# A change to a kernel

A Trainium2 kernel in Tile. Each change is traced through the code before it is run; then its result is given, and at the end why.

## The inputs

From the reference program:

~~~python
D_MODEL = 1024
BATCH = 1
SEQ = 2048
DEPTH = 2
DEC_BATCH = 1
DEC_SEQ = 64
PAST_LEN = 256
CHUNK = 64
HEAD_DIM = 64
N_HEADS_A = 16
N_KV_A = 2
WINDOW_A = 128
PAST_CHUNKS_A = WINDOW_A // CHUNK
N_HEADS_B = 16
PAST_CHUNKS_B = 8
REL_CLIP_B = 128
T5_BUCKETS = 32
T5_MAX_DIST = 128
WIDTH_A = N_HEADS_A * HEAD_DIM
WIDTH_B = N_HEADS_B * HEAD_DIM
IN_A = 2 * WIDTH_A + 2 * N_KV_A * HEAD_DIM
IN_B = 2 * WIDTH_B + 2 * N_HEADS_B * HEAD_DIM
EPS = 1e-6
NEG_INF = -1e30
kernel_name = 'hybrid_streaming_swa_sink_chunkband_step'
_drawn_inputs = setup_inputs
def setup_inputs(seed: int = 0) -> dict:
    key = jax.random.key(seed)
    ks = jax.random.split(key, 20)
    f32 = jnp.float32
    la = min(WINDOW_A, PAST_LEN)
    lb = min(PAST_CHUNKS_B * CHUNK, PAST_LEN)
    nrm = lambda k, shape, s=1.0: (jax.random.normal(k, shape, f32) * s).astype(f32)
    return {
        'x_prompt': nrm(ks[0], (BATCH, SEQ, D_MODEL)),
        'x_sample': nrm(ks[1], (DEC_BATCH, DEC_SEQ, D_MODEL)),
        'cache_k_a': nrm(ks[2], (DEC_BATCH, la, N_KV_A, HEAD_DIM)),
        'cache_v_a': nrm(ks[3], (DEC_BATCH, la, N_KV_A, HEAD_DIM)),
        'cache_k_b': nrm(ks[4], (DEC_BATCH, lb, N_HEADS_B, HEAD_DIM)),
        'cache_v_b': nrm(ks[5], (DEC_BATCH, lb, N_HEADS_B, HEAD_DIM)),
        't5_table': nrm(ks[6], (T5_BUCKETS, N_HEADS_A), 0.3),
        'norm_a': 1.0 + nrm(ks[7], (D_MODEL,), 0.02),
        'w_in_a': nrm(ks[8], (D_MODEL, IN_A), D_MODEL ** -0.5),
        'q_norm_a': 1.0 + nrm(ks[9], (HEAD_DIM,), 0.02),
        'k_norm_a': 1.0 + nrm(ks[10], (HEAD_DIM,), 0.02),
        'sinks_a': nrm(ks[11], (N_HEADS_A,), 0.5),
        'w_out_a': nrm(ks[12], (WIDTH_A, D_MODEL), WIDTH_A ** -0.5),
        'norm_b': 1.0 + nrm(ks[13], (D_MODEL,), 0.02),
        'w_in_b': nrm(ks[14], (D_MODEL, IN_B), D_MODEL ** -0.5),
        'q_norm_b': 1.0 + nrm(ks[15], (HEAD_DIM,), 0.02),
        'k_norm_b': 1.0 + nrm(ks[16], (HEAD_DIM,), 0.02),
        'rel_bias_b': nrm(ks[17], (N_HEADS_B, 2 * REL_CLIP_B + 1), 0.3),
        'w_out_b': nrm(ks[18], (WIDTH_B, D_MODEL), WIDTH_B ** -0.5),
    }
def setup_inputs(seed=0):
    import zlib
    import numpy as np
    out = dict(_drawn_inputs(seed))
    spreads = {}
    factors = {'t5_table': 2.804,
     'norm_a': 2.834,
     'q_norm_a': 8.0,
     'sinks_a': 64.0,
     'norm_b': 2.726,
     'q_norm_b': 8.0,
     'rel_bias_b': 4.377}
    for name, (base, spread) in spreads.items():
        noise = np.random.default_rng([zlib.crc32(name.encode()), seed]).standard_normal(out[name].shape)
        drawn = base * np.exp(spread * noise) if base else spread * noise
        out[name] = __import__('jax').numpy.asarray(drawn.astype(out[name].dtype))
    for name, factor in factors.items():
        out[name] = (out[name] * factor).astype(out[name].dtype)
    return out
~~~

## The kernel

This version passes the check below. Parts that the changes do not touch are left out, as marked.

~~~python
import math
from contextlib import ExitStack
import concourse.bass as bass
import concourse.tile as tile
from concourse import mybir
from concourse.masks import make_identity
from concourse._compat import with_exitstack
F32 = mybir.dt.float32
F32R = mybir.dt.float32r
AF = mybir.ActivationFunctionType
ALU = mybir.AluOpType
AX = mybir.AxisListType
P = 128
D = 1024
KC = 8
SEQ = 2048
TS = 64
TOK = SEQ + TS
UT = 256
NU = SEQ // UT
NT = SEQ // P
NO = 8
OT = TOK // NO
HD = 64
CA = 128
CB = 256
EPS = 1e-6
BIG = 1e30
VL = 383
WB = 3
XB = 3
XR = 5
XN = 7
EARLY = 3
MORE = 4.7
WN = 15
WP = 5
AVG_A = 5.02
AL, AP_ = 0.7, 4
BL, BP_ = 1.8, 4
FR = 0.6
KEEP = [1, 1] + [0] * (NU - 1)
PACE_B = 2.45
PACE_S = 2.9
# ... lines 45 to 50 stand in the diff
    tc: tile.TileContext,
    x0: bass.AP,
    x0_rows: bass.AP,
    w_kv_a: bass.AP,
    w_qg_a: bass.AP,
    w_o_a: bass.AP,
    w_in_b: bass.AP,
    w_o_b: bass.AP,
    norms: bass.AP,
    qk_gain: bass.AP,
    k_gain_row: bass.AP,
    sinks: bass.AP,
    t5_table: bass.AP,
    t5_onehot: bass.AP,
    rel_rev: bass.AP,
    ckt_a: bass.AP,
    cv_a: bass.AP,
    ckt_b: bass.AP,
    cv_b: bass.AP,
# ... lines 70 to 75 stand in the diff
    vb_p: bass.AP,
    ka_s: bass.AP,
    va_s: bass.AP,
    kb_s: bass.AP,
    vb_s: bass.AP,
):
# ... lines 82 to 87 stand in the diff
    def const(shape, name, dt=F32):
# ... lines 89 to 95 stand in the diff
    scores_pool = [None]
    psum_a = psum_b = lambda tag, cols, bufs: psum(tag, cols, bufs, scores_pool[0])
    load = nc.sync.dma_start
    store = nc.sync.dma_start
    ident = const([P, P], "ident")
    make_identity(nc, ident)
    ones = const([P, 2], "ones")
    nc.vector.memset(ones, 1.0)
    mhalf = const([P, 16], "mhalf")
    nc.vector.memset(mhalf, -0.5)
    epst = const([P, 2], "epst")
    nc.vector.memset(epst, EPS)
    gain = const([P, 2, KC], "gain")
    load(gain, norms)
    qkg = const([P, 4], "qkg")
    qsc = const([P, 2], "qsc")
    ksc = const([P, 2], "ksc")
    kgr = const([P, 2, 2 * HD], "kgr")
# ... lines 114 to 116 left out
    held = {}
# ... lines 118 to 136 left out
    def bias_vectors_a():
        oh = held["oh"]
        ps = psum("tp", 512, 1)
        nc.tensor.matmul(ps[:16, :VL], tab[:32, :16], oh[:32, :VL], start=True, stop=True)
        held["va"] = va = t("row", [P, VL], 2)
        nc.vector.tensor_scalar(va[:16, :VL], ps[:16, :VL], -1.0, 1.0, op0=ALU.mult, op1=ALU.mult)
    def bias_vectors_b():
        held["vb"] = vb = t("res", [P, 2 * OT], 2)
        vr = t("res", [P, 2 * OT], 2)
        load(vr[:16, :257], rel_rev)
        nc.vector.memset(vb[:16, 0:127], 0.0)
        nc.vector.tensor_scalar(
            vb[:16, 127:383], vr[:16, 0:256], vr[:16, 0:1], -1.0, op0=ALU.subtract, op1=ALU.mult
        )
    def keep(layer):
        store(vec[layer], held[("va", "vb")[layer]][:16, :VL])
    def spread(layer, q):
        for h in range(4 * q, 4 * q + 4):
            row = t("row", [P, VL], 2)
            ld = load(row, vec[layer, h].partition_broadcast(P))
            st = store(skew[layer, h], row)
# ... lines 158 to 164 stand in the diff
            near = b
        else:
            b = BT[:, 640 * (head % 3) : 640 * (head % 3) + 640]
            near = b[:, 384:640]
            if head < 3:
                nc.gpsimd.memset(b[:, 0:384], 0.0)
        src = skew[layer, head, 0, 127:128]
        load(near, bass.AP(tensor=src.tensor, offset=src.offset, ap=[[VL - 1, P], [1, 256]]))
        nc.gpsimd.memset(near[0:64, 192:256], BIG)
        if layer == 0 or head < 3:
            nc.gpsimd.memset(b[64:128, 0:64], BIG)
        return b
    def spread_first():
        row = t("ph", [P, 6, 256], 2, F32R).bitcast(F32).rearrange("p a b -> p (a b)")[:, : 4 * VL]
        src = vec[0, 0]
        ld = load(
            row.rearrange("p (h v) -> p h v", v=VL),
            bass.AP(tensor=src.tensor, offset=src.offset, ap=[[0, P], [VL, 4], [1, VL]]),
# ... lines 183 to 187 left out
        load(b, bass.AP(tensor=src.tensor, offset=src.offset, ap=[[VL - 1, P], [P * VL, 4], [1, 256]]))
# ... lines 189 to 191 left out
    def copy_caches(i):
        dst, src, n = (
# ... lines 194 to 200 left out
    og = [dr.tile([P, KC, TOK], F32, tag=n, name=n) for n in ("oga", "ogb")]
    x1 = dr.tile([P, KC, TOK], F32, tag="x1", name="x1")
    xs = dr.tile([P, 2 * KC * TOK], F32, tag="xsa", name="xsa")
    xo = dr.tile([P, 4 * NU + 1, 8 * P], F32, tag="xo", name="xo")
    class Item:
        pass
    class Background:
        def __init__(self):
            self.queue, self.anchors, self.cost, self.lazy = [], {}, 0.0, False
        def put(self, cost, fn, urgent=False, lazy=False):
            it = Item()
            it.fn, it.cost, it.urgent = fn, cost, urgent
            if urgent:
                self.queue.insert(sum(q.urgent for q in self.queue), it)
            else:
                self.queue.append(it)
            self.cost += cost
            if not (self.lazy or lazy):
                self.run(it)
            return it
# ... lines 221 to 223 left out
        def run(self, it):
            if it.fn is None:
                return
            fn, it.fn = it.fn, None
            self.queue.remove(it)
            self.cost -= it.cost
            traced = nc.cur_bb.bb.instructions
            start = len(traced)
            fn()
            for x in traced[start:]:
                a = self.anchors.get(x.engine)
                if a is not None and self.lazy:
                    tc.add_manual_dep(
                        x, a.name,
                        mybir.DependencyInfo(mybir.DependencyClass.NoSync, mybir.DependencyReason.DATA),
                        reason="background",
                    )
        def drain(self, budget):
            while self.queue and budget > 0:
                budget -= self.queue[0].cost
                self.run(self.queue[0])
# ... lines 245 to 251 stand in the diff
            for c in range(KC // J):
                chunks.append((src[c // 2, :, J * (c % 2) : J * (c % 2 + 1), :], C, J, J * c))
        spare = 3 if len(specs) > 1 else 0
        def fetch():
            c = len(raws)
            if c < len(chunks):
                src, C, J, _ = chunks[c]
                if spare and c % 2 and c > WB:
                    raw = t("p", [P, 640], 3)[:, :512]
                else:
                    raw = t("wraw", [P, 512], WB)
                rv = raw.rearrange("p (k c) -> p k c", k=J)
                held["w"] = load(rv, src).ins
                raws.append(rv)
        def split(i, w):
# ... lines 267 to 272 stand in the diff
                    nc.scalar.copy(wh, rv)
                    nc.vector.tensor_tensor(wl, rv, wh.bitcast(F32), op=ALU.subtract)
                else:
                    for j in range(J):
                        s = gain[:, g, k0 + j : k0 + j + 1]
                        r = nc.scalar.activation(wh[:, j, :], rv[:, j, :], AF.Identity, scale=s)
                        if C == 256:
                            held["wh"] = r.ins
                        nc.vector.scalar_tensor_tensor(
                            wl[:, j, :], rv[:, j, :], s, wh[:, j, :].bitcast(F32),
                            op0=ALU.mult, op1=ALU.subtract,
                        )
                fetch()
            return fn
        ws, todo = [], []
        for i, (_, C, J, k0) in enumerate(chunks):
            if k0 == 0:
                ws.append([])
            w = Item()
            todo.append((i, w))
            for j in range(J):
                ws[-1].append((w, j))
        def emit(m=len(chunks)):
            while len(raws) < min(WB + spare, len(chunks)):
                fetch()
            for _ in range(min(m, len(todo))):
                i, w = todo.pop(0)
                w.item = bg.put(0.66, split(i, w), lazy=filler.n > 0)
        return ws, fetch, emit
    def weights_of(w, k):
# ... lines 303 to 308 stand in the diff
        v = xx[:, : 4 * T].rearrange("p (e k s) -> p e k s", e=2, k=2)
        return v[:, 0], v[:, 1]
    def load_act(src, o, T, squares=False, joint=False, lead=None, cache=None, cached=False):
        x = Item()
        x.parts, x.items, x.squares, x.sum = [], [], [], []
        raws = []
        def kept(c):
            return cache[:, o * 2 * KC + 4 * c * T : o * 2 * KC + 4 * (c + 1) * T]
        if cached:
            for c in range(4):
                xx = t("xx", [P, 4 * OT], XN, F32R)
                held["last"] = load(xx[:, : 4 * T].bitcast(F32), kept(c)).ins
                x.parts.append(parts_of(xx, T, joint))
            return x
        def fetch():
            c = len(raws)
            if c < 4:
                raw = t("xraw", [P, 2 * OT], XR)
                rv = raw[:, : 2 * T].rearrange("p (k s) -> p k s", k=2)
                held["last"] = load(rv, src[:, 2 * c : 2 * c + 2, o : o + T]).ins
                raws.append(rv)
        def split(c):
            def fn():
                if len(raws) <= c:
                    bg.run(x.squares[c - XB])
                rv = raws[c]
                xx = t("xx", [P, 4 * OT], XN, F32R)
                xh, xl = parts = parts_of(xx, T, joint)
                if joint:
                    nc.scalar.copy(xh[:, :, :T], rv)
                    nc.gpsimd.tensor_tensor(xh[:, :, T:], rv, xh[:, :, :T].bitcast(F32), op=ALU.subtract)
                else:
                    nc.scalar.copy(xh, rv)
                    nc.gpsimd.tensor_tensor(xl, rv, xh.bitcast(F32), op=ALU.subtract)
                x.parts.append(parts)
                if cache is not None:
                    store(kept(c), xx[:, : 4 * T].bitcast(F32))
                if not squares:
                    fetch()
            return fn
        def square(c):
            def fn():
                s2 = t("res", [P, 2 * OT], 2)[:, : 2 * T].rearrange("p (k s) -> p k s", k=2)
                sq = nc.scalar.activation(s2, raws[c], AF.Square)
                if lead is not None and c > 0:
                    behind(sq.ins, held["wh"])
                part = t("ev", [P, 256], 4)[:, : 2 * T if joint else T]
                nc.vector.tensor_tensor(part[:, :T], s2[:, 0], s2[:, 1], op=ALU.add)
                if x.sum:
                    nc.vector.tensor_tensor(x.sum[0][:, :T], x.sum[0][:, :T], part[:, :T], op=ALU.add)
                else:
                    x.sum.append(part)
                if joint and c == 3:
                    nc.vector.tensor_copy(x.sum[0][:, T:], x.sum[0][:, :T])
                fetch()
            return fn
        for _ in range(XB):
# ... lines 366 to 385 left out
    def add_squares(half, m, o, rv):
        s2 = [t("pa", [P, 384], 4)[:, :OT] for _ in range(2)]
        for k in range(2):
            nc.scalar.activation(s2[k], rv[:, k], AF.Square)
        def fn():
            if half or m == 3:
                nc.vector.tensor_tensor(s2[0], s2[0], s2[1], op=ALU.add)
            cut = (o // UT + 1) * UT
            for t0, t1 in ((o, cut), (cut, o + OT)):
                a, b = (s2[k][:, t0 - o : t1 - o] for k in range(2))
                acc = sums_of(t0, t1 - t0)
                if half or m == 3:
                    b = acc
                nc.vector.tensor_tensor(acc, a, b, op=ALU.add)
                if half == 1 and m == 3 and t0 == SEQ:
                    nc.vector.tensor_copy(sums_of(TOK, TS), sums_of(SEQ, TS))
        return fn
    def scales_of(t0, t1):
        ps = psum("o", 512, 1)
# ... lines 405 to 413 left out
    def token_scales(layer, unit, x, ps):
# ... lines 415 to 418 left out
        _, T, tiles = unit
# ... lines 420 to 433 left out
    def row_scales(unit):
        _, T, tiles = unit
        w = len(tiles)
        tt = tiles[0][0]
        acc = t("ms", [P, 4])
        for i, (_, t0, n) in enumerate(tiles):
            r0 = (tt + i) * P
            for h in range(2):
                raw = t("xraw", [P, 2 * OT], XR)
                for d in range(0, P, n):
                    load(raw[d : d + n, 0:512], x0_rows[r0 : r0 + n, 512 * h : 512 * h + 512])
                s2 = t("res", [P, 2 * OT], 2)
# ... lines 446 to 454 left out
    def project_b(e, n, xc, w, res):
        ps = psum("pj", 512, 2)
        for k in range(KC):
            wh, wl = weights_of(w, k)
# ... lines 459 to 466 left out
            else:
                xh, xl = (a[:, k % 4] for a in xc.op["A%d%d" % (e + 1, k // 4 + 1)])
# ... lines 469 to 477 left out
    def operand(xx):
        v = xx[:, : 8 * P].rearrange("p (e k s) -> p e k s", e=2, k=4)
        return v[:, 0], v[:, 1]
    def load_b(unit, hp):
        u, T, tiles = unit
        x = Item()
        x.op, x.items = {}, []
        def cached(n, i):
            xx = t("xx", [P, 4 * OT], XN, F32R)
# ... lines 487 to 492 left out
        if T == TS:
# ... lines 494 to 496 left out
            raw = t("xraw", [P, 2 * OT], XR)[:, :512].rearrange("p (k s) -> p k s", k=8)
            held["last"] = load(raw, x1[:, :, SEQ:TOK]).ins
            def fn():
                xx = t("xx", [P, 4 * OT], XN, F32R)
                x.joint = v = xx[:, : 8 * P].rearrange("p (k s) -> p k s", k=8)
                split(xx, v[:, :, :TS], v[:, :, TS:], raw, 4 * NU)
# ... lines 503 to 505 left out
        raw = {}
# ... lines 507 to 512 left out
        def part(n, src):
            def fn():
                xx = t("xx", [P, 4 * OT], XN, F32R)
                xh, xl = operand(xx)
                split(xx, xh, xl, raw[src], 4 * u + SLOT[n])
                x.op[n] = xh, xl
# ... lines 519 to 526 left out
    def project(tile_, xc, w, C, res, ps=None):
        tt, t0, n = tile_
        ps = ps or psum("pj", 512, 2)
        for k in range(KC):
            wh, wl = weights_of(w, k)
            xh, xl = xc.parts[k // 2]
# ... lines 533 to 539 left out
            else:
                xh, xl = (a[:, k % 2, t0 : t0 + n] for a in (xh, xl))
# ... lines 542 to 549 left out
    def evacuate(layer, tt, n, ps, C, G, b=None):
# ... lines 551 to 561 left out
        for dst, src in pieces:
# ... lines 563 to 569 left out
    def head_norm(n, src, whole=False):
        H = src.shape[1] // HD
        f = []
        def squares_whole():
            sq = t("sq", [P, 256], 2)
# ... lines 575 to 580 left out
        def squares():
            sq = t("sq", [P, 256], 2)
# ... lines 583 to 591 left out
        def scale():
            fv = f[0][:n, :H]
            sv = src.rearrange("p (h d) -> p h d", d=HD)
            nc.vector.tensor_tensor(sv, sv, fv.unsqueeze(2).to_broadcast([n, H, HD]), op=ALU.mult)
        return [bg.put(0.15 * H, squares_whole if whole else squares, True), bg.put(0.1 * H, scale, True)]
    def gate(n, g):
        def fn():
            W = g.shape[1]
            e = t("sq", [P, 256], 2)
            nc.scalar.activation(e[:n, :W], g, AF.Tanh, scale=0.5)
            nc.vector.scalar_tensor_tensor(g, e[:n, :W], 1.0, g, op0=ALU.add, op1=ALU.mult)
        return [bg.put(0.3, fn)]
    def split_v(n, src, vt):
        sv = src.rearrange("p (h d) -> p h d", d=HD)
        nc.scalar.copy(vt[:n, :, 0:HD], sv)
        nc.gpsimd.tensor_tensor(vt[:n, :, HD:P], sv, vt[:n, :, 0:HD].bitcast(F32), op=ALU.subtract)
    def store_kv(layer, n, kn, v, kdst, vdst):
        def fn():
            ko = t("sq", [P, 256], 2)[:, : 2 * HD]
            nc.gpsimd.tensor_tensor(ko[:n], kn, kgr[:n, layer, :], op=ALU.mult)
# ... lines 612 to 622 stand in the diff
            held["VB"] = t("VT", [P, NT, 2 * HD], 1), t("VS", [P, 3, 2 * HD], 1)
        return held["VB"]
    def split_to(dst_hi, dst_lo, src, scale=None):
        if scale is None:
            a = nc.scalar.copy(dst_hi, src)
            b = nc.vector.tensor_tensor(dst_lo, src, dst_hi.bitcast(F32), op=ALU.subtract)
        else:
            a = nc.scalar.activation(dst_hi, src, AF.Identity, scale=scale)
            b = nc.vector.scalar_tensor_tensor(
                dst_lo, src, scale, dst_hi.bitcast(F32), op0=ALU.mult, op1=ALU.subtract
            )
        return a, b
    def load_cache(ktsrc, vsrc, C, both):
        st = t("res", [P, 2 * OT], 2)
        raw, r2, rv = st[:, 0:256], st[:, 128:256], st[:, 256:512]
        load(raw[:, :C], ktsrc)
        if both:
            split_to(KSA[0:64, 0:C], KSA[64:128, 0:C], raw[0:64, :C])
            split_to(KSB[64:128, 0:C], KSB[0:64, 0:C], raw[64:128, :C])
        else:
            load(r2[0:64, :C], ktsrc[64:128, :])
            split_to(KSA[0:64, 0:C], KSA[64:128, 0:C], raw[0:64, :C])
            split_to(KSB[0:64, 0:C], KSB[64:128, 0:C], r2[0:64, :C])
        rvv = rv[:, : C].rearrange("p (c h d) -> p c h d", h=2, d=HD)
        load(rvv, vsrc)
        nt = C // P
        if both:
            nc.scalar.copy(value_tiles()[1][:, :nt], rvv.rearrange("p c h d -> p c (h d)"))
            return
        for c in range(nt):
            split_to(VS[:, c, :, 0:HD], VS[:, c, :, HD:P], rvv[:, c])
    def transpose(out, in_):
# ... lines 655 to 661 stand in the diff
    for q in Q2:
        zero(q[64:128])
    def low_queries():
        turn[0] += 1
        return Q2[turn[0] % 2]
    class Filler:
        def __init__(self):
            self.jobs, self.n, self.gen, self.done, self.total = [], -1, None, 0.0, 0.0
            self.attending = False
        def add(self, prefetch, weights, gen, early=True):
            j = Item()
            j.prefetch, j.weights, j.gen, j.early = prefetch, weights, gen, early
            self.jobs.append(j)
        def step(self):
            if self.gen is None:
# ... lines 677 to 699 left out
            if not self.attending:
                bg.drain(FR * c)
            return True
        def to(self, mark):
            while self.done < mark - 0.01 and self.step():
                pass
    filler = Filler()
    finished = {}
    def layer_a():
        items = []
        st = Item()
        st.w, st.x, st.bias, st.emit = {}, {}, {}, {}
        def add_unit(qd, place, unit):
# ... lines 713 to 719 left out
            def prefetch():
# ... lines 721 to 731 left out
            def weights(*m):
# ... lines 733 to 738 left out
            def take_kv(it, ps):
                tt, t0, n = it.tile
                last = u == NU
# ... lines 742 to 754 left out
            def both(gens):
                left, c = list(gens), [0.0] * len(gens)
# ... lines 757 to 764 left out
            def first():
# ... lines 766 to 783 left out
            def gen():
# ... lines 785 to 823 left out
        def keys(it):
# ... lines 825 to 827 left out
            tp = psum_a("sa", 512, 4)[:, :n]
# ... lines 829 to 841 left out
        def turned(it, done):
            tp = psum("tp", 512, 1)
# ... lines 844 to 870 left out
        def lows(it):
# ... lines 872 to 879 left out
        def scores(it):
# ... lines 881 to 891 left out
            K = (KA, KB)[kv]
            if u == NU:
                K = (KSA, KSB)[kv]
# ... lines 895 to 904 left out
            for h in range(4):
                if h % 2 == 0:
                    S = psum_a("sa", 512, 4)
# ... lines 908 to 952 left out
        def outputs(it):
# ... lines 954 to 956 left out
            O = psum("o", 512, 1)
# ... lines 958 to 995 left out
    def gate_t(GT, n):
        J = GT.shape[1]
        gt = t("gt", [P, 256], 1)
# ... lines 999 to 1001 left out
    def finish_pairs(Ov, gtv, n, dst):
        J = gtv.shape[1]
        o1 = t("o1", [P, 256])
# ... lines 1005 to 1011 left out
    def layer_b():
        its = []
        st = Item()
        st.w, st.x, st.bias, st.emit = {}, {}, {}, {}
        def add_unit(hp, unit):
# ... lines 1017 to 1020 left out
            last = u == NU
            cols = slice(2 * hp * HD, (2 * hp + 2) * HD)
            def prefetch():
# ... lines 1024 to 1027 left out
            def weights(*m):
# ... lines 1029 to 1035 left out
            def take_vg(e, v, g):
                tt, _, n = tiles[e]
# ... lines 1038 to 1041 left out
            def keep_kv(e, v):
                tt, _, n = tiles[e]
# ... lines 1044 to 1049 left out
            def gen():
# ... lines 1051 to 1056 left out
                gt = t("pb", [P, 256], 6).rearrange("p (e d) -> p e d", e=2)
# ... lines 1058 to 1072 left out
        def queries(it):
# ... lines 1074 to 1079 left out
            tp = psum("tp", 512, 1)
# ... lines 1081 to 1095 left out
            def low(hh, rows):
                def fn():
                    nc.vector.scalar_tensor_tensor(
                        q2[rows, hh, :T], qt[hh], qsc[rows, 1:2], q1[rows, hh, :T].bitcast(F32),
                        op0=ALU.mult, op1=ALU.subtract,
                    )
                    nc.vector.scalar_tensor_tensor(
                        kd[hh][halves[1 - hh]], kt[hh], gk[rows], kd[hh][rows].bitcast(F32),
                        op0=ALU.mult, op1=ALU.subtract,
                    )
                    nc.vector.tensor_copy(q1[halves[1 - hh], hh, :T], q1[rows, hh, :T].bitcast(F32))
                return fn
            it.todo = [bg.put(1.0, low(hh, rows), True) for hh, rows in enumerate(halves)]
        def scores(it, i, h):
# ... lines 1110 to 1114 left out
            last = u == NU
# ... lines 1116 to 1130 left out
            S = psum_b("sb", 1024, 2)
            rows = halves[h]
            o = 512 - near
            for c0, c1 in ((0, near), (near, nk)):
                if c0 == c1:
                    continue
                kk = K[:, k0 + c0 : k0 + c1]
                dst = S[:n, o + c0 : o + c1]
# ... lines 1139 to 1167 left out
        def values(it, i, h):
            u, T, tiles = it.unit
            last = u == NU
# ... lines 1171 to 1183 left out
            copy = (nc.scalar.copy, nc.vector.tensor_copy)[i]
# ... lines 1185 to 1193 left out
        def outputs(it):
            u, T, tiles = it.unit
            last = u == NU
            sizes = it.sizes
            O, gt = it.O, it.gt
# ... lines 1199 to 1201 left out
            else:
# ... lines 1203 to 1206 left out
                for kt in range(max(tb - 4, 0), ta + 1):
                    mm.append((vb[:, kt], kt - it.base, 0, UT))
                if ta < 4:
                    mm.append((vb[:, tb], tb - it.base, P, UT))
            for x, (v, c, q0, q1_) in enumerate(mm):
                for h, rows in enumerate(halves):
                    nc.tensor.matmul(
                        O[rows, q0:q1_], v[:, rows], it.pt[h][:, c, q0:q1_],
                        start=x == 0, stop=x == len(mm) - 1,
                        tile_position=(0, rows.start),
                    )
            o1 = t("o1", [P, 256])[:, :T]
            nc.vector.tensor_tensor(o1, O[:, :T], gt[:, 0], op=ALU.mult)
            store(og[1][:, it.hp, u * UT : u * UT + T], o1)
            finished[1, u] = finished.get((1, u), 0) + 1
        def pipeline():
            filler.attending = False
            bg.lazy = True
# ... lines 1225 to 1231 stand in the diff
            prev = pend = None
            for x, it in enumerate(its):
                heads = [(i, h) for h in range(2) for i in range(len(it.unit[2]))]
                c0 = filler.done
                end, near = c0 + (PACE_B if len(heads) == 4 else PACE_S) * len(heads), 1e9
                if x + 2 < len(its):
                    near = its[x + 2].mark
                    if len(its[x + 1].unit[2]) + len(its[x + 2].unit[2]) < 4:
                        near += MORE
                    end = max(its[x + 2].mark, min(end, its[x + 3].mark - 1.0 if x + 3 < len(its) else end))
                def goal(s):
                    filler.to(c0 + min((end - c0) * s / (2 * len(heads)), (near - c0) * s / NS))
                for y, (i, h) in enumerate(heads):
# ... lines 1245 to 1247 left out
                    bg.share(BL, BP_)
                    goal(2 * y + 1)
                    nxt = None
                    if prev is not None:
                        values(*prev)
                        bg.share(BL, BP_)
# ... lines 1254 to 1259 left out
                    goal(2 * y + 2)
                    if y == (QY if len(heads) == 4 else QS) and x + 1 < len(its):
                        queries(its[x + 1])
                        near = 1e9
                assert x + 2 >= len(its) or its[x + 2].ready
            values(*prev)
            filler.to(filler.done + 1.3)
            gates(prev[0])
            filler.to(filler.done + 1.3)
            assert pend is None
# ... lines 1270 to 1289 stand in the diff
                w = st.w
                for m in range(4):
# ... lines 1292 to 1313 stand in the diff
                                held.pop("sq")()
# ... lines 1315 to 1340 stand in the diff
    (512, D),
    (P, 2 * HD),
    (P, 2 * HD),
    (CB, D),
    (CB, D),
]
def _t5_onehot():
    import numpy as np
    rel = np.arange(VL) - 255
    n = np.abs(rel)
# ... lines 1351 to 1353 left out
    oh = np.zeros((32, VL), np.float32)
    oh[b, np.arange(VL)] = 1.0
    return oh
def kernel(**inputs):
# ... lines 1358 to 1413 left out
    ins["ck_a_rows"] = np.stack(
        [a["cache_k_a"][0].reshape(CA, 2 * HD), a["cache_v_a"][0].reshape(CA, 2 * HD)]
    )
    ins["ck_b_rows"] = np.stack(
        [a["cache_k_b"][0].reshape(CB, D), a["cache_v_b"][0].reshape(CB, D)]
    )
    nc = _bacc.Bacc("TRN2", target_bir_lowering=False, num_devices=1, dynamic_dma_scratch_size=1024)
    arrays, args = {}, []
    for name, arr in ins.items():
        arr = np.ascontiguousarray(arr)
        arrays[f"in_{name}_dram"] = arr
        args.append(
            nc.dram_tensor(f"in_{name}_dram", arr.shape, _mybir.dt.from_np(arr.dtype), kind="ExternalInput").ap()
        )
    for i, shape in enumerate(_OUTS):
        args.append(nc.dram_tensor(f"out_{i}_dram", shape, _mybir.dt.float32, kind="ExternalOutput").ap())
    with _tile.TileContext(nc, schedule_with_timeline_sim=True) as tc:
# ... lines 1431 to 1437 stand in the diff
~~~

## The check

Each version is built for the chip and then run in the instruction-level simulator with its race detector on. The run must end, and the outputs must be finite and agree with the reference within bounds. A version can fail by a data race, a semaphore race, a deadlock, NaN or inf, wrong values, a read of memory that it has not written, or a refusal by the build. The simulator fills memory that was never written with NaN and refuses most reads of bytes that still belong to an earlier tile. Tile gives a tile its slot at its first write; tiles of one tag take their slots in the order in which the code first writes them, while other ready work may be reordered; a deadlock over slots is found when the kernel is built. The race detector takes semaphore waits and drains, with what follows from them, as order. Queue order serves between TensorE's matmuls and transposes, except in the row-tile case below; on another engine it does not order a compute instruction's write after an earlier compute instruction's read, whatever the distance. It also counts as data races, when nothing orders them, two engines on one PSUM bank and 32-partition quadrant, reads included; two matmuls from different row tiles of one tiling mode into one bank and quadrant; and two Pool instructions in which different Q7 cores both read or both write the same 16 partitions, the cores being counted from each operand's start partition. A wait on an engine's compute instruction covers its earlier compute instructions. Most reads of SBUF or PSUM bytes last written under another tensor's name are refused, padding included.

## Change 1, to the kernel above

~~~diff
--- before.py
+++ after.py
@@ -45,6 +45,11 @@
 QY = 1
 QS = 0
 NS = 4
+DT = 256
+ATTENTION = {
+    "p", "ph", "pl", "q1", "G", "gt", "o1", "pa", "pb", "sq", "f", "nm", "sm", "VT", "VS",
+}
+AHEAD = 2
 @with_exitstack
 def hybrid_encoder_kernel(
     ctx: ExitStack,
@@ -70,6 +75,7 @@
     ck_a_rows: bass.AP,
     ck_b_rows: bass.AP,
     y: bass.AP,
+    y_s: bass.AP,
     ka_p: bass.AP,
     va_p: bass.AP,
     kb_p: bass.AP,
@@ -82,6 +88,8 @@
     nc = tc.nc
     cp = ctx.enter_context(tc.tile_pool(name="cp", bufs=1))
     sb = ctx.enter_context(tc.tile_pool(name="sb", bufs=2))
+    attention = ExitStack()
+    at = attention.enter_context(tc.tile_pool(name="at", bufs=1, reuse_waits="tile"))
     pp = ctx.enter_context(tc.tile_pool(name="pp", bufs=2, space=bass.MemoryType.PSUM))
     dr = ctx.enter_context(tc.tile_pool(name="dr", bufs=1, space=bass.MemoryType.DRAM))
     uid = [0]
@@ -89,7 +97,10 @@
         return cp.tile(shape, dt, tag=name, name=name)
     def t(tag, shape, bufs=2, dt=F32):
         uid[0] += 1
-        return sb.tile(shape, dt, tag=tag, name=f"{tag}_{uid[0]}", bufs=bufs)
+        pool = at if tag in ATTENTION else sb
+        return pool.tile(shape, dt, tag=tag, name=f"{tag}_{uid[0]}", bufs=bufs)
+    def lasting(shape, name, dt=F32):
+        return at.tile(shape, dt, tag=name, name=name, bufs=1)
     def psum(tag, cols, bufs, pool=None):
         uid[0] += 1
         return (pool or pp).tile([P, cols], F32, tag=tag, name=f"{tag}_{uid[0]}", bufs=bufs)
@@ -158,7 +169,7 @@
             if layer or q:
                 behind(ld.ins, held["last"])
                 behind(st.ins, held["last"])
-    BT = const([P, 3 * 640], "BT")
+    BT = lasting([P, 3 * 640], "BT")
     def bias_tile(layer, head):
         if layer == 0:
             b = BT[:, 256 * (head % 7) : 256 * (head % 7) + 256]
@@ -245,7 +256,7 @@
         def share(self, least, parts):
             self.drain(max(least, self.cost / parts))
     bg = Background()
-    def load_weights(g, *specs):
+    def load_weights(g, *specs, small=-1):
         chunks, raws = [], []
         for src, C in specs:
             J = 512 // C
@@ -267,6 +278,12 @@
             def fn():
                 _, C, J, k0 = chunks[i]
                 rv = raws[i]
+                if i == small:
+                    w.h, w.l = ([t("ev", [P, 256], 4, F32R) for _ in range(2)] for _ in range(2))
+                    for e in range(2):
+                        split_to(w.h[e], w.l[e], rv[:, 0, 256 * e : 256 * e + 256])
+                    fetch()
+                    return
                 w.h = wh = t("wh", [P, J, C], WN, F32R)
                 w.l = wl = t("wl", [P, J, C], WN, F32R)
                 if g is None:
@@ -303,6 +320,12 @@
         wt, j = w[k]
         bg.run(wt.item)
         return wt.h[:, j, :], wt.l[:, j, :]
+    def weight_columns(w, k, c0, n):
+        wt, j = w[k]
+        bg.run(wt.item)
+        if isinstance(wt.h, list):
+            return tuple(a[c0 // 256][:, c0 % 256 : c0 % 256 + n] for a in (wt.h, wt.l))
+        return tuple(a[:, j, c0 : c0 + n] for a in (wt.h, wt.l))
     def parts_of(xx, T, joint):
         if joint:
             return xx[:, : 4 * T].rearrange("p (k s) -> p k s", k=2), None
@@ -612,11 +635,11 @@
             store(kdst, ko[:n])
             store(vdst, v)
         return bg.put(0.1, fn)
-    KA = const([P, SEQ], "KA", F32R)
-    KB = const([P, SEQ], "KB", F32R)
+    KA = lasting([P, SEQ], "KA", F32R)
+    KB = lasting([P, SEQ], "KB", F32R)
     VT = t("VT", [P, NT, 2, P], 1, F32R)
-    KSA = const([P, CB + TS], "KSA", F32R)
-    KSB = const([P, CB + TS], "KSB", F32R)
+    KSA = lasting([P, CB + TS], "KSA", F32R)
+    KSB = lasting([P, CB + TS], "KSB", F32R)
     VS = t("VS", [P, 3, 2, P], 1, F32R)
     def value_tiles():
         if "VB" not in held:
@@ -655,7 +678,7 @@
         n = in_.shape[0]
         nc.tensor.transpose(out, in_, ident[:n, :n])
     halves = [slice(0, 64), slice(64, 128)]
-    Q2 = [const([P, 512], f"q2_{i}", F32R) for i in range(2)]
+    Q2 = [lasting([P, 512], f"q2_{i}", F32R) for i in range(2)]
     turn = [0]
     def zero(x):
         nc.gpsimd.memset(x.bitcast(F32), 0.0)
@@ -1225,7 +1248,7 @@
             zero(value_tiles()[1][TS:, 2])
             for q in Q2:
                 zero(q[0:64, 256:512])
-            filler.to(its[1].mark - 3.0)
+            filler.to(its[1].mark - 5.12)
             queries(its[0])
             filler.to(its[1].mark)
             filler.attending = True
@@ -1270,20 +1293,20 @@
             filler.to(filler.done + 2.6)
             outputs(prev[0])
         return pipeline
-    def output_jobs(layer, half, xin, xout):
+    def output_jobs(layer, half, xin, xout, W, count, early=True, small=-1):
         st = Item()
         st.x, st.emit = {}, None
         def weights(*m):
             if st.emit is None:
-                (st.w,), _, st.emit = load_weights(None, ((w_o_a, w_o_b)[layer][half], 512))
+                (st.w,), _, st.emit = load_weights(None, ((w_o_a, w_o_b)[layer][half], 512), small=small)
             st.emit(*m)
         def add_unit(j):
-            o = j * OT
+            o = j * W
             def prefetch():
                 for u, T, tiles in units:
-                    if u * UT < o + OT and u * UT + T > o:
+                    if u * UT < o + W and u * UT + T > o:
                         assert finished[layer, u] == (4 * len(tiles), 8)[layer]
-                st.x[j] = x = load_act(og[layer], o, OT)
+                st.x[j] = x = load_act(og[layer], o, W)
                 return x
             def gen():
                 oc = st.x.pop(j)
@@ -1292,22 +1315,22 @@
                     if m % 2 == 0:
                         c = 4 * half + m
                         res = t("res", [P, 2 * OT], 2)
-                        rv = res.rearrange("p (k s) -> p k s", k=2)
-                        load(rv, xin[:, c : c + 2, o : o + OT])
+                        rv = res[:, : 2 * W].rearrange("p (k s) -> p k s", k=2)
+                        load(rv, xin[:, c : c + 2, o : o + W])
                     ps = psum("pj", 512, 2)
                     for k in range(KC):
                         oh, ol = (a[:, k % 2, :] for a in oc.parts[k // 2])
-                        wh, wl = (a[:, m * P : (m + 1) * P] for a in weights_of(w, k))
-                        nc.tensor.matmul(ps[:, :OT], wh, oh, start=k == 0, stop=False)
-                        nc.tensor.matmul(ps[:, :OT], wh, ol, start=False, stop=False)
-                        nc.tensor.matmul(ps[:, :OT], wl, oh, start=False, stop=k == KC - 1)
+                        wh, wl = weight_columns(w, k, m * P, P)
+                        nc.tensor.matmul(ps[:, :W], wh, oh, start=k == 0, stop=False)
+                        nc.tensor.matmul(ps[:, :W], wh, ol, start=False, stop=False)
+                        nc.tensor.matmul(ps[:, :W], wl, oh, start=False, stop=k == KC - 1)
                         if k < KC - 1:
-                            yield 3 * OT / 2400
-                    nc.vector.tensor_tensor(rv[:, m % 2], ps[:, :OT], rv[:, m % 2], op=ALU.add)
+                            yield 3 * W / 2400
+                    nc.vector.tensor_tensor(rv[:, m % 2], ps[:, :W], rv[:, m % 2], op=ALU.add)
                     if "sq" in held:
                         held.pop("sq")()
                     if m % 2:
-                        store(xout[:, c : c + 2, o : o + OT], rv)
+                        store(xout[:, c : c + 2, o : o + W], rv)
                         if layer == 0:
                             held["sq"] = add_squares(half, m, o, rv)
                             if half == 1 and j == NO - 1 and m == 3:
@@ -1315,26 +1338,236 @@
                     if m == 3:
                         key = ("x1", "y")[layer], j
                         finished[key] = finished.get(key, 0) + 1
-                    yield 3 * OT / 2400
-            filler.total += 96 * OT / 2400
-            filler.add(prefetch, weights if j == 0 else None, gen)
-        for j in range(NO):
+                    yield 3 * W / 2400
+            filler.total += 96 * W / 2400
+            filler.add(prefetch, weights if j == 0 else None, gen, early)
+        for j in range(count):
             add_unit(j)
+        return st
+    def sample_output(st):
+        raw, res = (t("xraw", [P, 2 * OT], XR)[:, :512].rearrange("p (k s) -> p k s", k=KC) for _ in range(2))
+        load(raw, og[1][:, :, SEQ:TOK])
+        load(res, x1[:, :, SEQ:TOK])
+        xx = t("xx", [P, 4 * OT], XN, F32R)
+        x = xx[:, : 8 * P].rearrange("p (k s) -> p k s", k=KC)
+        nc.scalar.copy(x[:, :, :TS], raw)
+        nc.gpsimd.tensor_tensor(x[:, :, TS:], raw, x[:, :, :TS].bitcast(F32), op=ALU.subtract)
+        def work(half):
+            ps = psum("pj", 512, 2)
+            rt = psum("tp", 512, 1)
+            for k in (0, 7, 1, 2, 3, 4, 5, 6):
+                wide = 256 if isinstance(st[half].w[k][0].h, list) else 512
+                for c in range(0, 512, wide):
+                    wh, wl = weight_columns(st[half].w, k, c, wide)
+                    out = ps[:, c : c + wide]
+                    if k == 0:
+                        nc.tensor.matmul(out, x[:, k], wh, start=True, stop=False)
+                    nc.tensor.matmul(out[:TS], x[:, k, :TS], wl, start=False, stop=False, skip_group_check=wide < 512)
+                    if k > 0:
+                        nc.tensor.matmul(out, x[:, k], wh, start=False, stop=k == 6, skip_group_check=wide < 512)
+            for m in range(4):
+                transpose(rt[:TS, m * P : (m + 1) * P], res[:, 4 * half + m])
+            a = t("res", [P, 2 * OT], 2)[:, :512]
+            nc.scalar.copy(a, ps)
+            nc.vector.tensor_tensor(a[:TS], ps[:TS], a[TS:], op=ALU.add)
+            nc.vector.tensor_tensor(a[:TS], rt[:TS], a[:TS], op=ALU.add)
+            store(y_s[:, 512 * half : 512 * half + 512], a[:TS])
+        return work
+    def block_output(ow, pw, st):
+        LAST = (SEQ - 2 * DT) // (2 * DT)
+        s = Item()
+        s.A, s.R, s.x, s.T, s.turn = {}, {}, {}, {}, 0
+        def ot(tag, shape, bufs, dt=F32):
+            uid[0] += 1
+            return ow.tile(shape, dt, tag=tag, name=f"{tag}_{uid[0]}", bufs=bufs)
+        def banks():
+            s.turn += 1
+            if s.turn % 4 == 3:
+                return [psum("pj", 512, 2) for _ in range(2)]
+            if s.turn % 4 == 0:
+                return [psum("tp", 512, 1), psum("o", 512, 1)]
+            w = psum("pw", 1024, 2, pw)
+            return [w[:, :512], w[:, 512:]]
+        def weight_raw(k):
+            q = {}
+            for pair in (((1, 1), (0, 1)), ((0, 0), (1, 0))):
+                r = ot("R", [P, 1024], 6)
+                for e, (i, n) in enumerate(pair):
+                    q[i, n] = v = r[:, 512 * e : 512 * e + 512]
+                    kk = 4 * i + k
+                    load(v, w_o_b[n, kk // 2, :, kk % 2, :])
+            s.q = q
+        def weight_sums(k):
+            q = s.q
+            t3, t2, t1, t4 = q[0, 1], q[0, 0], q[1, 1], q[1, 0]
+            op = nc.vector.tensor_tensor
+            op(t3, q[1, 1], t3, op=ALU.subtract)
+            op(t2, t2, t3, op=ALU.add)
+            if k % 2 == 0:
+                s.t4 = ot("p1", [P, 1024], 2)
+            keep4 = s.t4[:, 512 * (k % 2) : 512 * (k % 2) + 512]
+            op(keep4, t4, t2, op=ALU.subtract)
+            op(t1, t1, t2, op=ALU.subtract)
+            for n, v in (("t2", t2), ("t3", t3), ("t1", t1)):
+                w = ot("tw", [P, 2, 512], 12, F32R)
+                split_to(w[:, 0], w[:, 1], v)
+                s.T[n, k] = w[:, 0], w[:, 1]
+            s.last = keep4
+        def weight_last(k, v):
+            def fn():
+                w = t("wh", [P, 1, 512], WN, F32R)[:, 0], t("wl", [P, 1, 512], WN, F32R)[:, 0]
+                split_to(w[0], w[1], v)
+                s.T["t4", k] = w
+            return fn
+        def columns(n, k, m):
+            if n[0] == "t":
+                return tuple(a[:, m * P : m * P + P] for a in s.T[n, k])
+            i, j = int(n[1]), int(n[2])
+            return weight_columns(st[j].w, 4 * i + k, m * P, P)
+        def pair(x):
+            return x.rearrange("p (k s) -> p k s", k=2)
+        def raw(b, i, j):
+            if b >= LAST:
+                return
+            o = 2 * DT * (b + 1) + i * DT
+            out = []
+            for c in range(2):
+                if (i, j) == (0, 1) or (i, j, c) == (1, 1, 1):
+                    r = ot("oq", [P, 512], 3)
+                else:
+                    r = t("xraw", [P, 2 * OT], XR)[:, :512]
+                k = 4 * j + 2 * c
+                load(pair(r), og[1][:, k : k + 2, o : o + DT])
+                out.append(r)
+            s.A[b, i, j] = out
+        def residual(b, i, j):
+            if b >= LAST:
+                return
+            o = 2 * DT * (b + 1) + i * DT
+            s.R[b, i, j] = r = ot("R", [P, 1024], 6)
+            load(r.rearrange("p (k s) -> p k s", k=4), x1[:, 4 * j : 4 * j + 4, o : o + DT])
+        def operand(g):
+            b, n = divmod(g, 7)
+            if b >= LAST:
+                return
+            A = lambda i, j: s.A[b, i, j]
+            op = nc.vector.tensor_tensor
+            if n == 1:
+                s.A[b, "s1"] = [ot("os", [P, 512], 4) for _ in range(2)]
+                s.A[b, "s2"] = [ot("os", [P, 512], 4) for _ in range(2)]
+            out = []
+            for c in range(2):
+                if n == 1:
+                    op(s.A[b, "s1"][c], A(1, 0)[c], A(1, 1)[c], op=ALU.add)
+                    op(s.A[b, "s2"][c], s.A[b, "s1"][c], A(0, 0)[c], op=ALU.subtract)
+                elif n == 3:
+                    op(A(1, 0)[c], A(0, 0)[c], A(1, 0)[c], op=ALU.subtract)
+                elif n == 6:
+                    s2 = s.A[b, "s2"][c]
+                    op(s2, A(0, 1)[c], s2, op=ALU.subtract)
+                key = ((b, 0, 0), (b, "s2"), (b, 0, 1), (b, 1, 0), (b, "s1"), (b, 1, 1), (b, "s2"))[n]
+                a = s.A[key][c]
+                xx = t("xx", [P, 4 * OT], XN, F32R)
+                hi, lo = xx[:, :512], xx[:, 512:1024]
+                nc.scalar.copy(hi, a)
+                e = nc.vector if c else nc.gpsimd
+                e.tensor_tensor(lo, a, hi.bitcast(F32), op=ALU.subtract)
+                out.append((pair(hi), pair(lo)))
+            s.x[g] = out
+        def product(b, n):
+            g = 7 * b + n
+            if n == 2:
+                raw(b + 1, 0, 0)
+            elif n == 3:
+                residual(b + 1, 0, 0)
+                residual(b + 1, 0, 1)
+            elif n == 4:
+                raw(b + 1, 1, 0)
+                raw(b + 1, 1, 1)
+            elif n == 5:
+                raw(b + 1, 0, 1)
+                residual(b + 1, 1, 1)
+                residual(b + 1, 1, 0)
+            operand(g + AHEAD)
+            x = s.x.pop(g)
+            name = "ababcbc"[n]
+            first = n in (0, 1, 4)
+            if first:
+                s.bank[name] = banks()
+            acc = s.bank[name]
+            w = ("w00", "t2", "w10", "t3", "t1", "t4", "w11")[n]
+            R = lambda i, j: s.R[b, i, j]
+            def add(e, i, j, srcs):
+                r = R(i, j)
+                e.tensor_tensor(r[:, 512 * h : 512 * h + 512], srcs, r[:, 512 * h : 512 * h + 512], op=ALU.add)
+            if n == 0:
+                p1 = ot("p1", [P, 1024], 2)
+            for h in range(2):
+                for e in range(2):
+                    m = 2 * h + e
+                    dst = acc[h][:, DT * e : DT * e + DT]
+                    for k in range(4):
+                        xh, xl = (a[:, k % 2] for a in x[k // 2])
+                        wh, wl = columns(w, k, m)
+                        nc.tensor.matmul(dst, wh, xh, start=first and e == 0 and k == 0, stop=False, skip_group_check=True)
+                        nc.tensor.matmul(dst, wh, xl, start=False, stop=False, skip_group_check=True)
+                        nc.tensor.matmul(dst, wl, xh, start=False, stop=k == 3, skip_group_check=True)
+                if n == 0:
+                    c = p1[:, 512 * h : 512 * h + 512]
+                    nc.scalar.copy(c, acc[h])
+                    for i, j in ((0, 1), (1, 1), (1, 0)):
+                        add(nc.gpsimd, i, j, c)
+                else:
+                    i, j = ((0, 1), (0, 0), (1, 1), (1, 1), (1, 0), (0, 1))[n - 1]
+                    add(nc.vector, i, j, acc[h])
+            if n in (2, 4, 5, 6):
+                o = 2 * DT * (b + 1) + i * DT
+                store(y[:, 4 * j : 4 * j + 4, o : o + DT], R(i, j).rearrange("p (k s) -> p k s", k=4))
+        s.bank = {}
+        def run(sample):
+            left = filler.total - filler.done
+            work = sample()
+            for k in range(4):
+                weight_raw(k)
+                weight_sums(k)
+                bg.put(0.7, weight_last(k, s.last), lazy=True)
+                filler.to(filler.done + left / 5)
+            raw(0, 0, 0)
+            raw(0, 1, 0)
+            raw(0, 1, 1)
+            operand(0)
+            raw(0, 0, 1)
+            for i, j in ((0, 1), (1, 1), (1, 0), (0, 0)):
+                residual(0, i, j)
+            filler.to(filler.total)
+            work(1)
+            work(0)
+            operand(1)
+            bg.drain(1e9)
+            for b in range(LAST):
+                for n in range(7):
+                    product(b, n)
+        return run
     with tc.manual_schedule(engines={mybir.EngineType.PE}):
         attend_a = layer_a()
         for half in range(2):
-            output_jobs(0, half, x0, x1)
+            output_jobs(0, half, x0, x1, OT, NO)
         attend_b = layer_b()
-        for half in range(2):
-            output_jobs(1, half, x1, y)
+        st = {1: output_jobs(1, 1, x1, y, DT, 2)}
+        st[0] = output_jobs(1, 0, x1, y, DT, 2, False, 7)
         with tc.tile_pool(name="pa", bufs=4, space=bass.MemoryType.PSUM) as scores_pool[0]:
             attend_a()
         with tc.tile_pool(name="pb", bufs=2, space=bass.MemoryType.PSUM) as scores_pool[0]:
             attend_b()
         filler.attending = False
-        filler.to(filler.total)
+        attention.close()
+        with tc.tile_pool(name="ow", bufs=1, reuse_waits="tile") as ow, tc.tile_pool(
+            name="pw", bufs=2, space=bass.MemoryType.PSUM, reuse_waits="tile"
+        ) as pw:
+            block_output(ow, pw, st)(lambda: sample_output(st))
 _OUTS = [
-    (P, KC, TOK),
+    (P, KC, SEQ),
+    (TS, D),
     (P, 2 * HD),
     (P, 2 * HD),
     (512, D),
@@ -1431,7 +1664,7 @@
         hybrid_encoder_kernel(tc, *args)
     r = _run(nc, [arrays], core_ids=[0])
     got = [r.results[0][f"out_{i}_dram"] for i in range(len(_OUTS))]
-    yt = got[0].transpose(2, 1, 0).reshape(1, TOK, D)
-    return (yt[:, :SEQ], yt[:, SEQ:]) + tuple(
-        got[i].reshape(1, got[i].shape[0], got[i].shape[1] // HD, HD) for i in range(1, len(_OUTS))
+    yt = got[0].transpose(2, 1, 0).reshape(1, SEQ, D)
+    return (yt, got[1].reshape(1, TS, D)) + tuple(
+        got[i].reshape(1, got[i].shape[0], got[i].shape[1] // HD, HD) for i in range(2, len(_OUTS))
     )
~~~

### Trace

1. Hunks in order.
- Constants `DT = 256`, `AHEAD = 2`, tag set `ATTENTION`; new output `y_s`.
- Pool `at` opened after `sb`, before `pp` and `dr`; `t` routes attention tags there; `lasting` moves BT, KA, KB, KSA, KSB, Q2 into it.
- `load_weights(small=)`: chunk 7 goes into four `ev` tiles (bufs 4); `weight_columns` slices them.
- `filler.to(its[1].mark - 5.12)`: pacing only.
- `output_jobs` takes width W and count; layer 1 runs two units of 256 tokens per half.
- `sample_output`: PSUM `pj`, `tp`; SBUF `xraw`, `xx`, `res`; output `y_s`.
- `block_output`: seven-product scheme, 3 blocks, pool `ow` (R 6, p1 2, tw 12, oq 3, os 4), PSUM `pw` 2 × 1024.
- Driver closes `at`, opens `ow` and `pw`; output shapes and host code change.

2. Space. PSUM: `pj` 2 + `tp` 1 + `o` 1 + `pw` 2 × 2 banks = 8 banks, with `pb` closed before. `ow` per partition: R 24 KiB, p1 8, tw 48, oq 6, os 8 = 94 KiB. `at` frees KA and KB 16, VT 16, BT 7.5, KSA/KSB 2.5, VS 3, Q2 4, ph 12, p 7.5, pa 6, pb 6, sq 2, gt 1, o1 2, and tags whose shapes are left out; the total cannot be formed.

3. Weight slots. With specs `(w, 512)`, J = 1 and there are 8 chunks. Half 1 takes 8 `wh`/`wl` slots, half 0 takes 7 plus `ev`: 15 = WN. `weight_last` needs 4 more. Can they be freed? st[1] k 0..3 (w01) is absent from the product list `("w00","t2","w10","t3","t1","t4","w11")`, so its last reader is `work(1)`, issued before the products. Names check: `columns("w10")` gives `st[0].w` k 4+k, rows 1 and columns 0; "w11" gives `st[1].w` k 4..7. `p1` slots: `s.t4` at k = 0 and k = 2 fill both; product 0's `p1` waits on `weight_last`, which needs only `work(1)`. No cycle appears there. Fetches of `wraw` or `p` tiles: `spare = 0` with one spec, so no `p` tile is asked for after the close.

4. Algebra of the weight sums. `q[i, n]` = W rows i, columns n. t3 = W11 − W01; t2 = W00 + t3 = W00 − W01 + W11; keep4 = W10 − t2; t1 = W11 − t2 = W01 − W00. Operands: s1 = A10 + A11, s2 = s1 − A00, s3 = A00 − A10, s4 = A01 − s2.
Bank a: P1 = A00·W00, then n = 2 adds A01·W10, giving C00. R00 gets only n = 2, as required. Bank b: n = 1 is s2·t2 = P6, added to R01; n = 3 adds s3·t3 = P7 and goes to R11; n = 5 adds A11·t4 and goes to R10. Bank c: n = 4 is s1·t1 = P5, to R11; n = 6 adds s4·W11 = P3, to R01.
C01 = P1 + P6 + P5 + P3; C11 = P1 + P6 + P7 + P5; C10 = P1 + P6 + P7 + A11·(W10 − t2). Scalar test of C10 with A10 = 1, others 0: s1 = s2 = 1, s3 = −1, giving t2 − t3 = W00, correct. With A11 = 1: t2 + W10 − t2 = W10, correct. The scheme is the Winograd form.

5. Flags in `product`. Each `acc[h]` is one bank; `start` is set only at e = 0, k = 0 of a first product. The Trainium skill, PSUM — Partial Sum Buffer, states that a first matmul clears the written-bits over the whole bank on the quadrants it writes, and that a later matmul without the flag overwrites where a bit is clear. So e = 1, k = 0 overwrites columns 256:512, and later products accumulate. This is the idiom with one start per bank. `banks()` turns for block 0 are 1, 2, 3: pw, pw, pj. Block 1 has tp/o, pw, pw, and block 2 has pj, tp/o, pw. Block 1's b (turn 5) reuses block 0's a slot, last read at n = 2, so it is free.

6. Operand slots. `xraw` (5): `sample_output` holds 2. `raw(0,0,0)`, `raw(0,1,0)` and `raw(0,1,1)` c = 0 ask for five more, along with the jobs' `load_act` raws. The sample `raw` is released after its split, while `res` is held until the transposes in `work(0)`. `raw(0,1,1)` c = 0 is the fifth: A00 × 2, A10 × 2, and `res` already fill five slots. A00 is last read at operand n = 3 and A10 at n = 3, so this load waits for `res`. `res` is freed by `work(0)`, which needs half 0's weights through `wraw` and comes after the remaining filler jobs on PE. If those jobs still fetch `xraw` tiles after this load in tag order, a cycle forms. After four steps of `left / 5`, the filler stands at 4/5 of the remainder. When the last prefetch is traced is decided in `Filler.step`, which is left out, so this stays open.

7. Flags in `sample_output.work(1)`. All chunks have `wide = 512`. At k = 0, `x[:, 0]` has 128 columns (hi in 0:64, lo in 64:128) and starts the bank; `wl` adds onto partitions 0:64. The other k values add. The result is right: `a[:TS] = ps[:TS] + a[TS:]` joins the hi and lo rows. One input is PSUM and one SBUF, so the SBUF start partitions cannot disagree. The next line, `rt[:TS] + a[:TS]`, also has a single PSUM input.

8. `work(0)`. k = 0 is chunk 0, a `wh` tile, so `wide = 512`: one start over all 512 columns sets every bit. Could k = 7 clear them? There `wide = 256`, and both matmuls have `start=False` because `if k == 0` is false. Columns 0:256 and 256:512 accumulate. Then k = 1..6 add, with the stop at k = 6. The order (0, 7, 1, …) keeps start and stop on full-width matmuls. The transposes write `rt` in the `tp` bank and leave `ps` alone; four 64 × 128 blocks overwrite disjoint columns.

9. `ev` tiles. Four live tiles fill bufs 4. `load_act(og[1], o, W)` has `squares=False`, so the `square` path that takes `ev` is not asked for here. They are written as F32R by `split_to` and read as matmul weights. In `columns`, m·128 with c0 // 256 and c0 % 256 stays inside each half.

10. R slots and in-place order. The eight weight raws rotate through 6 slots and are released after their splits; keep4 lives in `p1`. Block 0 takes 4. `residual(1,0,0)` and `(1,0,1)` at n = 3 take 5 and 6 (R00 already stored at n = 2); at n = 5 `(1,1,1)` and `(1,1,0)` use the slots of R00 and R11. s3 overwrites A10 at operand 3, after s1 was formed at operand 1. s4 overwrites s2 at operand 6, after operand 1's split. Offsets: o = 512, 1024, 1536 plus 0 or 256, covering 512..2047; the jobs cover 0..511. The GpSimd adds read only SBUF `p1` and `R`.

11. Weighing. The algebra, flags, banks and indices close on printed lines. What stays open is a slot cycle on `xraw` in step 6, the SBUF fit of `ow`, and precision loss from the sums, which the hi/lo splits keep near fp32. The riskiest new access is the accumulation into `dst` at e = 1, closed by `start=first and e == 0 and k == 0` on a bank-wide clear. The forecast is a pass, with deadlock as the main alternative.

Verdict before the run: it passes the check (chance of passing: 62 in 100).

### Result

The version passed the check.

## Why change 1 passed

A near version deadlocked:

~~~text
DeadlockException: Deadlock detected!
Tile xraw_5316_25841 (needed by I-25843, InstDMACopy from kernel.py::1349) is waiting for a slot of tag 'xraw' of pool 'sb' (bufs=5); all of that tag's slots are held by xraw_5310_25829, xraw_5311_25831, xraw_5312_25833, xraw_5313_25835, xraw_5314_25837.
Tile wh_5283_25666 (needed by I-25668, InstTensorCopy from kernel.py::650) is waiting for a slot of tag 'wh' of pool 'sb' (bufs=15); all of that tag's slots are held by wh_5033_24405, wh_5039_24429, wh_5042_24435, wh_5045_24441, wh_5050_24461, wh_5116_24745, wh_5120_24763, wh_5122_24767, wh_5210_25257, wh_5218_25303, wh_5221_25309, wh_5224_25315, wh_5231_25344, wh_5234_25350, wh_5236_25354.
[cut]
~~~

From that version to this one (the hunks that bear on the fault; 4 others are left out):

~~~diff
--- before.py
+++ after.py
@@ -1363,10 +1363,10 @@
                     if k == 0:
                         nc.tensor.matmul(out, x[:, k], wh, start=True, stop=False)
-                    nc.tensor.matmul(out[:TS], x[:, k, :TS], wl, start=False, stop=False)
+                    nc.tensor.matmul(out[:TS], x[:, k, :TS], wl, start=False, stop=False, skip_group_check=wide < 512)
                     if k > 0:
-                        nc.tensor.matmul(out, x[:, k], wh, start=False, stop=k == KC - 1)
+                        nc.tensor.matmul(out, x[:, k], wh, start=False, stop=k == 6, skip_group_check=wide < 512)
             for m in range(4):
                 transpose(rt[:TS, m * P : (m + 1) * P], res[:, 4 * half + m])
-            a = t("xraw", [P, 2 * OT], XR)[:, :512]
+            a = t("res", [P, 2 * OT], 2)[:, :512]
             nc.scalar.copy(a, ps)
             nc.vector.tensor_tensor(a[:TS], ps[:TS], a[TS:], op=ALU.add)
@@ -1524,5 +1527,5 @@
         def run(sample):
             left = filler.total - filler.done
-            lows = []
+            work = sample()
             for k in range(4):
                 weight_raw(k)
@@ -1533,5 +1536,4 @@
             raw(0, 1, 0)
             raw(0, 1, 1)
-            work = sample()
             operand(0)
             raw(0, 0, 1)
~~~

The tightest place is tag `xraw`, 5 slots. The deciding rule is Tile's, and the message bears it out: tiles of one tag are first written in code order, and a slot cycle stops the build.

In the near version `work = sample()` followed `raw(0, 0, 0)`, `raw(0, 1, 0)` and `raw(0, 1, 1)`. These take 2 + 2 + 1 = 5 `xraw` tiles, likely xraw_5310 to xraw_5314. After one `oq` tile, xraw_5316 is likely the sample's `raw`. Each holder is released only after an `operand` split into `xx`. Those `xx` tiles follow the sample's `xx`, which reads the waiting `raw`. The `wh` wait likely follows from this, since `weight_last` needs slots that `work(1)` frees.

Here `work = sample()` comes before every `raw` call in `run`. The sample's `raw` is released after its split. `res` and the four tiles of `raw(0, 0, 0)` and `raw(0, 1, 0)` fill the five slots, and the first load of `raw(0, 1, 1)` waits for the transposes in `work(0)`.

`a = t("res", [P, 2 * OT], 2)` keeps `a` out of the `xraw` order, so that the wait can end with `work(0)`. On `xraw`, the `a` of `work(1)` would queue behind that load and hold `rt` (`tp`, one slot), which `work(0)` needs: likely another cycle, not run.

On a chip. No chip run of this version is shown, and a pass in the simulator leaves that open.

The trace in hindsight. Step 6 came nearest: it counted the five `xraw` slots and saw the load wait for `res`, but left the cycle open on the left-out `Filler.step`. It did not check that `a` in `work` comes from tag `res`, on which the release of `res` depends. Step 11 named `dst` at e = 1 as the riskiest access; the near version points to `xraw` order instead. Step 2 (SBUF fit) and step 9 (other `ev` users) also rested on left-out lines. The pass settles, for the build and the simulator, the `xraw` cycle, the fit of `ow` and the precision of the sums.

To carry over. When a change adds long-lived tiles to a tag with few slots, list that tag's tiles in code order. For the first one that finds no slot, follow each holder's last reader through the other tags it needs (here `xx`, `tp`) to see whether it waits on that tile.
